# A change to a kernel

A Trainium2 kernel in raw Bass. Each change is traced through the code before it is run; then its result is given, and at the end why.

## The inputs

From the reference program:

~~~python
D_MODEL = 1024
BATCH = 1
SEQ = 512
DEPTH = 1
DEC_BATCH = 8
DEC_SEQ = 1
PAST_LEN = 4096
PAGE_SIZE = 128
D_MIX = D_MODEL
D_A = D_MIX // 4
W_A = 3
D_B = D_MIX // 4
W_B = 31
D_C = D_MIX // 2
H_C = 4
DK = D_C // H_C
DV = D_C // H_C
W_C = 4
CHUNK = 64
D_IN = 3 * D_A + 2 * D_B + 3 * D_C + D_C + 2 * H_C
N_GROUPS = 4
EXP_PER_GROUP = 8
N_EXPERTS = N_GROUPS * EXP_PER_GROUP
TOP_K = 2
D_EXPERT = D_MODEL // 4
EPS = 1e-6
kernel_name = 'hybrid_conv_conformer_gdn_hmoe_step'
_drawn_inputs = setup_inputs
def setup_inputs(seed: int = 0) -> dict:
    key = jax.random.key(seed)
    ks = jax.random.split(key, 26)
    def nrm(k, shape, scale):
        return jax.random.normal(k, shape, jnp.float32) * scale
    dt = jnp.exp(jax.random.uniform(ks[15], (DEPTH, H_C), jnp.float32, float(np.log(1e-3)), float(np.log(1e-1))))
    return {
        'x_prompt': nrm(ks[0], (BATCH, SEQ, D_MODEL), 1.0),
        'x_sample': nrm(ks[1], (DEC_BATCH, DEC_SEQ, D_MODEL), 1.0),
        'state_conv_a': nrm(ks[2], (DEPTH, DEC_BATCH, W_A - 1, D_A), 1.0),
        'state_conv_b': nrm(ks[3], (DEPTH, DEC_BATCH, W_B - 1, D_B), 0.5),
        'state_conv_qkv': nrm(ks[4], (DEPTH, DEC_BATCH, W_C - 1, 3 * D_C), 1.0),
        'state_delta': nrm(ks[5], (DEPTH, DEC_BATCH, H_C, DK, DV), 0.3),
        'norm1_g': 1.0 + nrm(ks[6], (DEPTH, D_MODEL), 0.02),
        'w_in': nrm(ks[7], (DEPTH, D_MODEL, D_IN), D_MODEL ** -0.5),
        'conv_a_w': nrm(ks[8], (DEPTH, W_A, D_A), W_A ** -0.5),
        'conv_b_w': nrm(ks[9], (DEPTH, W_B, D_B), W_B ** -0.5),
        'ln_b_g': 1.0 + nrm(ks[10], (DEPTH, D_B), 0.02),
        'ln_b_b': nrm(ks[11], (DEPTH, D_B), 0.02),
        'conv_c_w': nrm(ks[12], (DEPTH, W_C, 3 * D_C), W_C ** -0.5),
        'a_log': jnp.log(jax.random.uniform(ks[13], (DEPTH, H_C), jnp.float32, 1.0, 16.0)),
        'dt_bias': jnp.log(jnp.expm1(dt)),
        'o_norm_g': 1.0 + nrm(ks[14], (DEPTH, DV), 0.02),
        'w_out': nrm(ks[16], (DEPTH, D_MIX, D_MODEL), D_MIX ** -0.5),
        'norm2_g': 1.0 + nrm(ks[17], (DEPTH, D_MODEL), 0.02),
        'w_group': nrm(ks[18], (DEPTH, D_MODEL, N_GROUPS), D_MODEL ** -0.5),
        'w_router': nrm(ks[19], (DEPTH, N_GROUPS, D_MODEL, EXP_PER_GROUP), D_MODEL ** -0.5),
        'w_gate': nrm(ks[20], (DEPTH, N_EXPERTS, D_MODEL, D_EXPERT), D_MODEL ** -0.5),
        'w_up': nrm(ks[21], (DEPTH, N_EXPERTS, D_MODEL, D_EXPERT), D_MODEL ** -0.5),
        'w_down': nrm(ks[22], (DEPTH, N_EXPERTS, D_EXPERT, D_MODEL), D_EXPERT ** -0.5),
        'final_g': 1.0 + nrm(ks[23], (D_MODEL,), 0.02),
    }
def setup_inputs(seed=0):
    import zlib
    import numpy as np
    out = dict(_drawn_inputs(seed))
    spreads = {}
    factors = {'ln_b_g': 35.011,
     'ln_b_b': 14.004,
     'o_norm_g': 31.129,
     'final_g': 23.889,
     'norm2_g': 4.275}
    for name, (base, spread) in spreads.items():
        noise = np.random.default_rng([zlib.crc32(name.encode()), seed]).standard_normal(out[name].shape)
        drawn = base * np.exp(spread * noise) if base else spread * noise
        out[name] = __import__('jax').numpy.asarray(drawn.astype(out[name].dtype))
    for name, factor in factors.items():
        out[name] = (out[name] * factor).astype(out[name].dtype)
    return out
~~~

## The kernel

This version passes the check below. Parts that the changes do not touch are left out, as marked.

~~~python
from contextlib import ExitStack
import concourse.bass as bass
import numpy as np
from concourse import mybir
ALU = mybir.AluOpType
ACT = mybir.ActivationFunctionType
F32 = mybir.dt.float32
I32 = mybir.dt.int32
F32R = mybir.dt.float32r
AX_X = mybir.AxisListType.X
P = 128
D = 1024
KT = D // P
SEQ, NS = 512, 8
T = SEQ + NS
TT = SEQ // P
NT = TT + 1
ORDER = [TT] + list(range(TT))
HT = T // 2
DA = DB = 256
H = 4
# ... lines 22 to 45 left out
C_ID, C_UI, C_US, C_MN, C_ONE, C_LM = 0, 128, 256, 384, 512, 640
# ... lines 47 to 81 left out
def bcast(ap, n):
    return ap.unsqueeze(2).broadcast_to([ap.shape[0], ap.shape[1], n])
def build(nc, A, R):
    with ExitStack() as ctx:
        base = (nc.sbuf_base + 31) // 32 * 32
        class Region:
            def __init__(self, start, end):
                self.at, self.end = (start + 31) // 32 * 32, end
            def __call__(self, name, shape, dt=F32):
                n = 2 if dt == mybir.dt.bfloat16 else 4
                for d in shape[1:]:
                    n *= d
                t = nc.alloc_sbuf_tensor_at(name, shape, dt, offset=base + self.at)
                self.at += (n + 31) // 32 * 32
                assert self.at <= self.end, (name, self.at, self.end)
                return t
        def sem(name):
            return ctx.enter_context(nc.semaphore(name))
        h2d = nc.dram_tensor("h2_rows", [T, D], F32, kind="Internal").ap()
        tab = nc.dram_tensor("slot_table", [MAXROWS * NE, 1], I32, kind="Internal").ap()
        yd = nc.dram_tensor("expert_rows", [2 * T * 2, D // 2], F32, kind="Internal").ap()
        ps = ctx.enter_context(nc.psum_tensor("ps", [P, 8, 512], F32))
        K1 = 44064 + 256
        K2 = K1 + 55328
        K3 = K2 + 26208
        K4 = K3 + 16672
        K5 = (nc.sbuf_usable_end - base) // 32 * 32
# ... lines 109 to 114 stand in the diff
        parab = keep("parab", [P, 2, ROWS_AB])
        g1c = keep("g1c", [P, KT])
        wgt = keep("wgt", [P, 2, NT])
        pid = keep("pid", [P, 2, NT], I32)
        where = keep("where", [P, 2, NT], I32)
        graw = keep("graw", [P, NE // 2], I32)
        sraw = keep("sraw", [P, NE], I32)
        gidx = keep("gidx", [P, NE // 2], I32)
        sidx = keep("sidx", [P, NE], I32)
        idf = keep("idf", [P, 2, NE])
        more = keep("more", [1, NE], I32)
        moref = keep("moref", [1, 2, NE])
        ogc = keep("ogc", [P, 1])
        ogh = keep("ogh", [P, 1])
        epsc = keep("epsc", [P, 1])
        lnh = keep("lnh", [P, 2, 2])
        alog = keep("alog", [P, H])
        dtb = keep("dtb", [P, H])
        ss = keep("ss", [P, NT])
        rstd = keep("rstd", [P, NT])
        ba = keep("ba", [P, NT, 8])
        gw = keep("gw", [P, 10, NT, H])
        stq = keep("stq", [P, CQ, 27])
        sta = keep("sta", [P, 2, 2 + NS * 2])
        stp = keep("stp", [P, 2, WB - 1])
        small = keep("small", [P, CQ, NS])
        kq = keep("kq", [P, H, NS, 2])
        wr = keep("wr", [P, KT, NG + NE])
        nowhere = keep("nowhere", [P, MAXROWS * NE // P], I32)
        proj = Region(K1, K2)
# ... lines 145 to 147 left out
        at = [proj.at]
        wraw = [proj("wraw0", [P, KT, P])]
        late = Region(K1, K2)
        wout = late("wout", [P, KT, D])
        s0 = late("s0", [P, H, NS, P])
        g2b = late("g2b", [P, D])
        stb = Region(K5 - 1920, K5)("stb", [P, 2, NS * (WB - 1)])
        hT = Region(K2, K3)("hT", [P, KT, T])
        convd = Region(K2, K3)
        cv = [convd(f"cv{n}", [P, CV]) for n in range(CQ)]
        mixed = Region(K3, K4)
        yT = mixed("yT", [P, 8, T])
        first = Region(K4, K5 - 1920)
        at += [first.at + n * 4096 for n in range(WSLOTS - 1)]
        wraw += [first(f"wraw{s}", [P, KT, P]) for s in range(1, WSLOTS)]
        wlo = [Region(a, a + 4096)(f"wlo{s}", [P, KT, P], F32R) for s, a in enumerate(at)]
        raw = [first(f"raw{s}", [P, RAW]) for s in range(3)]
        begin = Region(first.at, first.at + 8704)
        hrow = [begin(f"hrow{s}", [P, KT, P]) for s in range(2)]
        silu = Region(first.at, first.at + 8704)
        th = [silu(f"th{s}", [P, CV]) for s in range(2)]
        sq = [silu(f"sq{s}", [P, CV]) for s in range(2)]
        first.at += 8704
# ... lines 171 to 174 left out
        convolved = Region(first.at, first.at + 6528)
# ... lines 176 to 178 left out
        gates = Region(K3 + 16 * T, K4)
# ... lines 180 to 188 left out
        delta = Region(K4, K5 - 1920)
# ... lines 190 to 201 left out
        AT = [delta(f"AT{z}", four) for z in range(2)]
        att = [delta(f"att{z}", four) for z in range(2)]
        BT = [[delta(f"BT{z}{s}", four) for s in range(2)] for z in range(2)]
        XX = [delta(f"XX{z}", [P, 2, TT, P]) for z in range(2)]
        vb = kb
        bsq = [delta(f"bsq{t}", [P, T]) for t in range(2)]
# ... lines 208 to 216 stand in the diff
        rowab2 = mix("rowab2", [18, DB])
        rowsb2 = mix("rowsb2", [120, 2, DB])
        rowb = mix("rowb", [WB - 1, DB])
        route = Region(K4, K5 - 49152)
        h2row = [route(f"h2row{s}", [P, KT, P]) for s in range(2)]
        h2T = route("h2T", [P, KT, P])
        tail = Region(K2 + 24576, K3)
# ... lines 224 to 226 left out
        sqj = route("sqj", [P, D], mybir.dt.bfloat16)
        eight = [route(f"eight{n}", [P, NT, NE]) for n in range(7)]
        wslots = [Region(a, a + 24576) for a in (K2, K5 - 49152, K5 - 24576, K1)]
        gu = [r(f"gu{n}", [P, 2, KT, F]) for n, r in enumerate(wslots)]
        wd = [r(f"wd{n}", [P, 2, D]) for n, r in enumerate(wslots)]
        moe = Region(K1 + 24576, K2)
        xg = [moe(f"xg{s}", [P, D]) for s in range(2)]
        xT = [moe(f"xT{s}", [P, KT, P]) for s in range(2)]
        ysb = [moe(f"ysb{s}", [P, D // 2]) for s in range(4)]
        yk = [Region(a, a + 8192)(f"yk{i}", [P, 2, D]) for i, a in enumerate(
            (K2, K2 + 8192, K5 - 49152, K5 - 49152 + 8192, K5 - 24576))]
        fsq = Region(K2 + 16384, K3)("fsq", [P, D])
        moe2 = Region(K3, K4)
# ... lines 240 to 247 left out
        yo = moe2("yo", [P, D // 2])
        otok = [moe2(f"otok{s}", [P, 1], I32) for s in range(2)]
        osid = moe2("osid", [P, 1], I32)
        further = Region(K4, K5 - 49152)
# ... lines 252 to 255 left out
        xo = [further(f"xo{s}", [CAP, D]) for s in range(2)]
        sfin = late("sfin", [P, H, P])
        nG, eGc, sc1, sc3, gdif, kds = (gw[:, n] for n in (2, 3, 4, 5, 6, 8))
        ident = cst[:, C_ID:C_ID + P]
# ... lines 260 to 267 left out
        def tokens(i):
            return slice(i * P, min((i + 1) * P, T))
        x_in = [sem(f"x_in{i}") for i in range(NT)]
        g1_in = sem("g1_in")
        consts_in, rows_in, small_in = sem("consts_in"), sem("rows_in"), sem("small_in")
# ... lines 273 to 288 left out
        states_ready, states_out = sem("states_ready"), sem("states_out")
# ... lines 290 to 307 left out
        finals_out = sem("finals_out")
        s0_in, wout_in = sem("s0_in"), sem("wout_in")
        ds_vec, ds_prod, ds_act, ds_row, ds_rowed, ds_diag = (
            sem("ds_vec"), sem("ds_prod"), sem("ds_act"), sem("ds_row"), sem("ds_rowed"), sem("ds_diag"))
        s0_decayed, s0_outer, s0_ready = sem("s0_decayed"), sem("s0_outer"), sem("s0_ready")
# ... lines 313 to 315 left out
        wout_done, x1_ready, x1_squared, r2_ready = sem("wout_done"), sem("x1_ready"), sem("x1_squared"), sem("r2_ready")
# ... lines 317 to 319 left out
        tab_written, slots_in, idx_ready = sem("tab_written"), sem("slots_in"), sem("idx_ready")
# ... lines 321 to 372 left out
        def _(sp):
            xp = A["x_prompt"].rearrange("o (i p) d -> (o i) p d", p=P)
            w_in_cols = A["w_in"].rearrange("o (p c) e -> (o p) c e", c=KT)
# ... lines 376 to 382 left out
            sp.dma_start(x[0:NS, TT, :], A["x_sample"].rearrange("b o d -> (b o) d")).then_inc(x_in[TT], 16)
            sp.dma_start(g1c[:, :], A["norm1_g"].rearrange("o (p c) -> (o p) c", c=KT)).then_inc(g1_in, 16)
            sp.dma_start(cst[:, :], A["consts"]).then_inc(consts_in, 16)
            for n in range(WSLOTS):
                load_tile(n)
            for dst, src in (
                (rowq[0:WC, :], A["conv_c_w"][0]),
                (rowq[WC:ROWS_Q, :], A["state_conv_qkv"].rearrange("o b j e -> (o b j) e")),
                (rowab[0:WB, :], A["conv_b_w"][0]),
                (rowab[LNG:LNG + 1, :], A["ln_b_g"]),
                (rowab[LNB:LNB + 1, :], A["ln_b_b"]),
                (rowab[CAW:STA, :], A["conv_a_w"][0]),
                (rowab[STA:ROWS_AB, :], A["state_conv_a"].rearrange("o b j e -> (o b j) e")),
                (rowsb[:, :, :], A["state_conv_b"].rearrange("o (a b) j e -> (o b j) a e", a=2)),
            ):
                sp.dma_start(dst, src).then_inc(rows_in, 16)
            for dst, src in (
                (wba[:, :, :], w_in_cols[:, :, 3328:3336]),
# ... lines 401 to 407 stand in the diff
                load_tile(n)
            w_router = A["w_router"][0]
            sp.dma_start(wr[:, :, 0:NG], A["w_group"].rearrange("o (p c) g -> (o p) c g", c=KT)).then_inc(wr_in, 16)
            for g in range(NG):
                sp.dma_start(wr[:, :, NG + g * EG:NG + (g + 1) * EG], w_router[g].rearrange("(p c) e -> p c e", c=KT)).then_inc(
                    wr_in, 16)
            sp.wait_ge(cleared, 3)
            sp.dma_start(tab.rearrange("(p n) o -> p (n o)", p=P), nowhere[:, :]).then_inc(slots_in, 16)
# ... lines 416 to 418 left out
            for h in range(H):
                sp.dma_start(s0[:, h], A["state_delta"][0, :, h].rearrange("b k v -> k b v")).then_inc(s0_in, 16)
            sp.dma_start(wout[:, :, :], A["w_out"].rearrange("o (k p) d -> (o p) k d", p=P)).then_inc(wout_in, 16)
            sp.dma_start(g2b[:, :], A["norm2_g"].broadcast_to([P, D])).then_inc(wout_in, 16)
            w_gu = [A[n].rearrange("o e (p c) f -> (o e) p c f", c=KT) for n in ("w_gate", "w_up")]
            w_down = A["w_down"].rearrange("o e (c p) d -> (o e) p c d", c=2)
            def load_expert(e, u):
                for n in range(2):
                    sp.dma_start(gu[u][:, n], w_gu[n][bass.ds(e, 1)].rearrange("o p c f -> (o p) c f")).then_inc(weights_in[u], 16)
                sp.dma_start(wd[u][:, :, :], w_down[bass.ds(e, 1)].rearrange("o p c d -> (o p) c d")).then_inc(weights_in[u], 16)
# ... lines 429 to 431 left out
            load_expert(1, 1)
            sp.dma_start(R["d_p"][0, 0].rearrange("h k v -> k h v"), sfin[:, :, :]).then_inc(finals_out, 16)
            sp.wait_ge(finals_out, 16)
            sp.wait_ge(states_ready, 5)
            for dst, src in (
                (R["cq_p"][0, 0], rowq2[0:3, :]),
                (R["cq_s"].rearrange("o b j e -> (o b j) e"), rowq2[3:27, :]),
                (R["ca_p"][0, 0], rowab2[0:2, :]),
                (R["ca_s"].rearrange("o b j e -> (o b j) e"), rowab2[2:18, :]),
                (R["cb_p"][0, 0], rowb[:, :]),
                (R["cb_s"].rearrange("o (a b) j e -> (o b j) a e", a=2), rowsb2[:, :, :]),
            ):
# ... lines 444 to 460 stand in the diff
            slots = tab.rearrange("(r e) o -> r (e o)", e=NE)[0:CAP]
            sp.dma_start(graw[0:CAP, :], slots[:, 0:NE // 2]).then_inc(slots_in, 16)
            sp.dma_start(graw[CAP:P, :], slots[:, NE // 2:NE]).then_inc(slots_in, 16)
            for half in range(2):
                sp.dma_start(sraw[half * CAP:(half + 1) * CAP, :], slots[:, :]).then_inc(slots_in, 16)
            for s in range(2):
                sp.wait_ge(h2_stored[s], 16 * ((NT + 1 - s) // 2))
            sp.wait_ge(logits_done, NT)
# ... lines 469 to 474 stand in the diff
                    load_expert(ROUND * it + u, u)
            sp.wait_ge(moe_done, 1)
            yrows = yd.rearrange("(r b) d -> r (b d)", b=2)
            for i in range(NT):
                n = rows(i)
                for k in range(2):
                    sp.dma_start(yk[i][0:n, k, :], yrows[k * T + ORDER[i] * P:k * T + ORDER[i] * P + n]).then_inc(x_in[i], 16)
            for i in range(NT):
                n = rows(i)
                sp.wait_ge(fin_ready, i + 1)
                dst = R["y_p"][0, tokens(ORDER[i]), :] if n == P else R["y_s"].rearrange("b o d -> (b o) d")
                sp.dma_start(dst, x[0:n, ORDER[i], :]).then_inc(finals_out, 16)
            sp.wait_ge(finals_out, (H + 1 + NT) * 16)
        @block.scalar
        def _(act):
# ... lines 490 to 502 left out
            copy(ss[:, :], ss[:, :], ACT.Sqrt, scale=1.0 / D, bias=epsc[:, :]).then_inc(x_squared, 1)
# ... lines 504 to 510 left out
                round_tokens(i)
                if i < WSLOTS - 1:
                    round_weights(i)
            def decays():
                act.wait_ge(ba_done, 1)
                act.wait_ge(cleared, 4)
# ... lines 517 to 523 stand in the diff
                copy(gw[:, 3, :, :], gw[:, 2, :, :], ACT.Exp, scale=-1.0).then_inc(g_scalar, 1)
                act.wait_ge(g_vector, 2)
                copy(gw[:, 5, :, :], gw[:, 4, :, :], ACT.Ln).then_inc(g_scalar, 1)
            def cumulated():
                act.wait_ge(g_summed, 1)
                act.wait_ge(g_ready, 2)
                copy(nG[:, 0:TT], ps[:, 7, 0:TT * H].rearrange("p (i h) -> p i h", h=H), ACT.Copy, scale=-1.0).then_inc(g_cols, 1)
                copy(eGc[:, 0:TT], ps[:, 7, 0:TT * H].rearrange("p (i h) -> p i h", h=H), ACT.Exp).then_inc(g_cols, 1)
            def evacuate(n):
# ... lines 533 to 542 left out
                elif n < ZG:
# ... lines 544 to 556 left out
                    copy(dst[:, WC - 1 + SEQ:RAW].rearrange("p (b j) -> p b j", j=WC)[:, :, WC - 1:WC],
                         sample.unsqueeze(2), ACT.Copy).then_inc(z_evac, 1)
# ... lines 559 to 619 left out
            def beside_level(hp, n):
# ... lines 621 to 624 left out
                if hp == 0 and n == 4:
                    act.wait_ge(b_pe, 2)
                    for half in range(2):
                        ins = copy(bsq[0][:, half * HT:(half + 1) * HT], ps[:, 3 + 4 * half, 0:HT], ACT.Sqrt, scale=1.0 / DB,
# ... lines 629 to 681 left out
            copy(srow[:, 0, :], ps[0:NS, 4, :], ACT.Copy).then_inc(ds_rowed, 1)
            copy(srow[:, 1, :], ps[0:NS, 5, :], ACT.Copy).then_inc(ds_rowed, 1)
# ... lines 684 to 689 left out
            copy(rowq2[:, 0:8 * P].rearrange("p (a b) -> p a b", a=2), ps[0:27, 6:8, :], ACT.Copy).then_inc(states_ready, 1)
            act.wait_ge(rows_turned, 5)
            copy(rowq2[:, 8 * P:], ps[0:27, 6, :], ACT.Copy).then_inc(states_ready, 1)
            copy(rowab2[:, :], ps[0:18, 7, 0:DB], ACT.Copy).then_inc(states_ready, 1)
            copy(rowb[:, :], ps[0:WB - 1, 7, DB:2 * DB], ACT.Copy).then_inc(states_ready, 1)
            act.wait_ge(rows_turned, 6)
            copy(rowsb2[:, :, :].rearrange("p a b -> p (a b)"), ps[0:120, 6, :], ACT.Copy).then_inc(states_ready, 1)
            def square_x1(i):
# ... lines 698 to 706 left out
                copy(ss[0:n, i:i + 1], ss[0:n, i:i + 1], ACT.Sqrt, scale=1.0 / D, bias=epsc[0:n, :]).then_inc(x1_squared, 1)
# ... lines 708 to 751 left out
            def xT_out(j, s):
                act.wait_ge(xg_turned, j + 1)
                copy(xT[s][:, :, :], ps[:, 6:8, :].rearrange("p b (c t) -> p (b c) t", t=P), ACT.Copy).then_inc(xT_ready, 1)
            def tanh_gate(e, s):
                act.wait_ge(up_done, e + 1)
                copy(gth[s][:, :], ps[:, s, 0:P], ACT.Tanh, scale=0.5).then_inc(up_tanh, 1)
# ... lines 758 to 763 stand in the diff
                n = rows(i)
                act.wait_ge(fin_added, 2 * i + 2)
                if i:
                    act.wait_ge(x1_squared, 2 * (NT + i))
                copy(fsq[0:n, :], x[0:n, ORDER[i], :], ACT.Square, accum_out=ss[0:n, i:i + 1]).then_inc(x1_squared, 1)
                act.wait_ge(x1_squared, 2 * (NT + i) + 1)
                copy(ss[0:n, i:i + 1], ss[0:n, i:i + 1], ACT.Sqrt, scale=1.0 / D, bias=epsc[0:n, :]).then_inc(x1_squared, 1)
        @block.gpsimd
        def _(pool):
# ... lines 773 to 788 left out
            def glu():
                pool.wait_ge(z_evac, ZA)
                for t in range(2):
                    for out, c in ((ub[t][:, WB - 1:], slice(0, SEQ)), (usb[:, t, :, WB - 1], slice(SEQ, T))):
# ... lines 793 to 801 left out
            def mix_a(t, step):
                parts = ((slice(0, SEQ), lambda j: ua[t][:, j:j + SEQ]), (slice(SEQ, T), lambda j: uas[:, t, :, j]))
# ... lines 804 to 852 left out
            for h in range(H):
                nc.gpsimd.tensor_tensor(s0[:, h], s0[:, h], bcast(sb[:, 2, h * NS:(h + 1) * NS], P), ALU.mult).then_inc(s0_decayed, 1)
            pool.wait_ge(oscaled, H)
            nc.gpsimd.memset(L[:, :, :], 0.0).then_inc(cleared, 1)
            pool.wait_ge(slots_in, 16)
# ... lines 858 to 937 left out
        def _(vec):
# ... lines 939 to 946 left out
            def evacuate_h(i):
# ... lines 948 to 950 left out
                nc.vector.tensor_tensor(hT[:, :, tokens(i)], ps[:, b:b + 2, :].rearrange("p b (c t) -> p (b c) t", t=P)[:, :, 0:n],
                                        bcast(g1c[:, :], n), ALU.mult).then_inc(hT_ready, 1)
# ... lines 953 to 967 left out
            )):
                vec.wait_ge(rows_turned, n + 1)
                if n == 2:
                    for t in range(2):
                        link(nc.vector.tensor_copy(dst[:, t], src[:, t]))
                    nc.vector.tensor_scalar(lnh[:, :, :], parab[:, :, LNG:LNB + 1], 0.5, None, ALU.mult).then_inc(params_ready, 1)
# ... lines 974 to 980 stand in the diff
            vec.wait_ge(ba_ready, 2)
            link(nc.vector.tensor_tensor(gw[:, 6], ba[:, :, 4:8], rows_of(dtb[:, :]), ALU.add))
            stt(out=gw[:, 2], in0=gw[:, 6], scalar=-1.0, in1=gw[:, 6], op0=ALU.mult, op1=ALU.max).then_inc(g_vector, 1)
            vec.wait_ge(g_scalar, 3)
            nc.vector.tensor_scalar(gw[:, 4], gw[:, 3], 1.0, None, ALU.add).then_inc(g_vector, 1)
# ... lines 986 to 993 left out
            for t in range(2):
                link(nc.vector.tensor_tensor(sprod[:, :, :], usb[:, t, :, :],
                                             parab[:, t, 0:WB].unsqueeze(1).broadcast_to([P, NS, WB]), ALU.mult))
# ... lines 997 to 1062 left out
            def mask(n):
                return cst[:, C_LM + n * P:C_LM + (n + 1) * P].unsqueeze(1).broadcast_to([P, TT, P])
            def over_chunks(ap):
                return ap.unsqueeze(1).broadcast_to([P, TT, P])
            tt = nc.vector.tensor_tensor
            def beside_level(hp, n):
                if hp == 0 and n == 2:
                    vec.wait_ge(b_pe, 1)
                    vec.wait_ge(b_conved, 2 * WB)
                    for t in range(2):
                        for half in range(2):
                            y = yT[:, 2 + t, half * HT:(half + 1) * HT]
                            ins = stt(out=y, in0=ps[:, 3 + 4 * half, 0:HT], scalar=-1.0 / DB, in1=y, op0=ALU.mult, op1=ALU.add)
                        ins.then_inc(b_vec, 1)
                if hp == 0 and n >= 5:
                    vec.wait_ge(b_act, 3)
                    half = slice((n - 5) * HT, (n - 4) * HT)
                    nc.vector.reciprocal(bsq[1][:, half], bsq[0][:, half]).then_inc(b_vec, 1)
                if hp == 1 and n == 1:
# ... lines 1082 to 1084 left out
                    for j, slot in enumerate((7, 1)):
                        tt(dg[:, j], bcast(gw[0:NS, slot, TT, :], NS), ident[0:NS, 0:NS].unsqueeze(1).broadcast_to([NS, H, NS]),
# ... lines 1087 to 1111 left out
            for hp in range(2):
                pairs = [(z, 2 * hp + z, 4 * z) for z in range(2)]
                for z, h, B in pairs:
                    if hp:
                        vec.wait_ge(o_done, both(z, hp))
                    nc.vector.tensor_copy(grep[z][:, :, :], bcast(gw[:, 7, 0:TT, h], P)).then_inc(rep_ready, 1)
                    nc.vector.tensor_copy(brep[z][:, :, :], bcast(gw[:, 1, 0:TT, h], P)).then_inc(rep_ready, 1)
# ... lines 1119 to 1124 left out
                for z, h, B in pairs:
# ... lines 1126 to 1130 left out
                    tt(XX[z][:, 1], over_chunks(ident), BT[z][0][:, :, :], ALU.subtract).then_inc(XT0_ready, 1)
# ... lines 1132 to 1141 left out
                for z, h, B in pairs:
                    vec.wait_ge(rows_done, both(z, hp + 1))
                    tt(kbG[z][:, :, :], bank(B), bcast(sc1[:, 0:TT, h], P), ALU.mult).then_inc(rows_scaled, 1)
                    tt(kd[z][:, :, :], bank(B), bcast(kds[:, 0:TT, h], P), ALU.mult).then_inc(rows_scaled, 1)
                    tt(vb[z][:, :, :], bank(B + 1), bcast(sc3[:, 0:TT, h], P), ALU.mult).then_inc(rows_scaled, 1)
# ... lines 1147 to 1173 left out
            nc.vector.reciprocal(rno[:, 1, :], rno[:, 0, :]).then_inc(onorm_ready, 1)
            vec.wait_ge(ds_vec, 8)
            for n in range(H):
                vec.wait_ge(ospread, n + 1)
                o = cv[8 + n][:, 0:T].rearrange("p (a b) -> p a b", a=2)
                b = (2, 4)[n % 2]
# ... lines 1180 to 1196 stand in the diff
                n = rows(i)
                vec.wait_ge(wout_done, i + 1)
                if n == P:
                    xi = x[0:n, ORDER[i], :].rearrange("p (a b) -> p a b", a=2)
                    ins = tt(xi, xi, ps[0:n, 2 * (i % 2):2 * (i % 2) + 2, :], ALU.add)
                else:
                    for g in range(4):
# ... lines 1204 to 1211 stand in the diff
                if i >= 2:
                    vec.wait_ge(h2_turned, i - 1)
                    vec.wait_ge(h2_stored[i % 2], 16 * (i // 2))
# ... lines 1215 to 1224 stand in the diff
            total = other
            def over_tiles(column, width, count):
                return cst[:, column:column + width].unsqueeze(1).broadcast_to([P, count, width])
            def first_of(hit, index, onehot, iota):
                link(ts(hit, hit, -99.0, 99.0, ALU.mult, ALU.add))
                link(tt(hit, hit, iota, ALU.add))
                link(reduce(index, hit, AX_X, ALU.min))
                link(tt(onehot, iota, bcast(index, NE), ALU.is_equal))
            def choose(start, end):
                r, count = slice(start, end), end - start
# ... lines 1235 to 1238 left out
                link(tt(g4[:, 0, r], gl, bcast(ns[:, 0, r], NG), ALU.subtract))
                link(tt(g4[:, 2, r], gl, bcast(ns[:, 0, r], NG), ALU.is_equal))
# ... lines 1241 to 1243 left out
                link(tt(m[:, r], over_tiles(C_GI, NE, count), bcast(ns[:, 3, r], NE), ALU.is_equal))
# ... lines 1245 to 1248 left out
                link(tt(hit[:, r], m[:, r], bcast(ns[:, 6, r], NE), ALU.is_equal))
# ... lines 1250 to 1252 left out
                link(tt(hit[:, r], m[:, r], bcast(ns[:, 7, r], NE), ALU.is_equal))
                first_of(hit[:, r], ns[:, 9, r], two[:, r], iota)
                link(tt(chosen[:, r], one[:, r], two[:, r], ALU.add))
                tt(chosen[:, r], chosen[:, r], bcast(cst[:, C_TILE + start:C_TILE + end], NE), ALU.mult).then_inc(routed, 1)
                tt(ns[:, 4, r], ns[:, 7, r], ns[:, 6, r], ALU.subtract).then_inc(rt_vec, 1)
            def place(start, end):
                r, count = slice(start, end), end - start
# ... lines 1260 to 1284 left out
                link(tt(moref[:, 0, :], moref[:, 0, :], moref[:, 1, :], ALU.add))
            nc.vector.tensor_copy(more[:, :], moref[:, 0, :]).then_inc(routed, 1)
            vec.wait_ge(rt_act, 2)
            link(reduce(ns[:, 1], g4[:, 1], AX_X, ALU.add))
            link(nc.vector.reciprocal(ns[:, 2], ns[:, 1]))
            link(ts(ns[:, 10], ns[:, 5], 1.0, None, ALU.add))
# ... lines 1291 to 1296 stand in the diff
            tt(gidx[:, :], idf[:, 0, 0:NE // 2], idf[:, 1, 0:NE // 2], ALU.add).then_inc(idx_ready, 1)
            vec.wait_ge(idx_ready, 1)
            link(nc.vector.tensor_copy(idf[:, 0, :], sraw[:, :]))
            ts(sidx[:, :], idf[:, 0, :], 2.0, cst[:, C_HALF:C_HALF + 1], ALU.mult, ALU.add).then_inc(idx_ready, 1)
            slot_of, past = (t[:, :, :].rearrange("p a b -> p (a b)") for t in oidf)
            link(nc.vector.tensor_copy(slot_of, oraw[:, :, :].rearrange("p a b -> p (a b)")))
# ... lines 1303 to 1305 left out
            count_groups(vec, "vec")
# ... lines 1307 to 1338 left out
                    vec.wait_ge(x_in[i], 16 + 2 * 16)
                    if k:
                        vec.wait_ge(fin_added, 2 * i + 1)
                    stt(out=x[0:n, ORDER[i], :], in0=yk[i][0:n, k, :], scalar=wgt[0:n, k, i:i + 1], in1=x[0:n, ORDER[i], :], op0=ALU.mult,
                        op1=ALU.add).then_inc(fin_added, 1)
            def finish(i):
# ... lines 1345 to 1350 stand in the diff
            for i in range(NT + 1):
                if i < NT:
                    add_rows(i)
                if i >= 1:
                    finish(i - 1)
        @block.tensor
        def _(pe):
            mm = nc.tensor.matmul
            turn = nc.tensor.transpose
            pe.wait_ge(consts_in, 16)
            for i in range(NT):
# ... lines 1362 to 1365 left out
                for c in range(KT):
                    last = turn(ps[:, 2 * (i % 2) + c // 4, c % 4 * P:c % 4 * P + n], hrow[i % 2][0:n, c, :], ident[0:n, 0:n])
                last.then_inc(h_turned, 1)
            pe.wait_ge(rows_in, 8 * 16)
            for n in range(CQ):
                last = turn(ps[:, 4, n * ROWS_Q:(n + 1) * ROWS_Q], rowq[:, n * P:(n + 1) * P], ident[0:ROWS_Q, 0:ROWS_Q])
            last.then_inc(rows_turned, 1)
            for t in range(2):
                last = turn(ps[:, 5, t * ROWS_AB:(t + 1) * ROWS_AB], rowab[:, t * P:(t + 1) * P], ident[0:ROWS_AB, 0:ROWS_AB])
            last.then_inc(rows_turned, 1)
            for t in range(2):
                for a in range(2):
                    last = turn(ps[:, 6, (2 * t + a) * 120:(2 * t + a + 1) * 120], rowsb[:, a, t * P:(t + 1) * P],
# ... lines 1379 to 1385 stand in the diff
                    for c in range(KT):
                        last = mm(ps[0:n, 7, i * 8:(i + 1) * 8], hT[:, c, tokens(i)], wba[:, c, :], start=c == 0, stop=c == KT - 1)
                last.then_inc(ba_done, 1)
            def project(n):
                s = n % WSLOTS
# ... lines 1391 to 1395 left out
                for half, (lo, hi) in enumerate(((0, 256), (256, T))):
# ... lines 1397 to 1399 left out
                    for c in range(KT):
                        for j, (weights, h) in enumerate(parts):
                            last = mm(ps[:, 2 * (n % 2) + half, 0:hi - lo], weights[:, c, :], h[:, c, lo:hi],
                                      start=c == 0 and j == 0, stop=c == KT - 1 and j == len(parts) - 1)
                last.then_inc(z_done, 1)
            def sum_squares(m):
# ... lines 1406 to 1411 left out
                for half in range(2):
                    last = mm(ps[0:8, 4 + half, 0:HC], column(j % 4), sq[j % 2][:, half * HC:(half + 1) * HC], start=j % 4 == 0,
                              stop=j % 4 == 3)
                last.then_inc(sums_done, 1)
            def spread_norm(j):
# ... lines 1417 to 1421 left out
                for half in range(2):
                    last = mm(ps[:, 6 + half, 0:HC], select(j % 4), rn[:, 1, half * HC:(half + 1) * HC], start=True, stop=True)
                last.then_inc(norms_spread, 1)
            for n in range(NZ + 4):
# ... lines 1426 to 1429 left out
                if n == ZQ - 1:
                    pe.wait_ge(g_ready, 2)
                    mm(ps[:, 7, 0:TT * H], incl, gw[:, 7, 0:TT, :], start=True, stop=True).then_inc(g_summed, 1)
# ... lines 1433 to 1436 left out
            def beside_level(hp, n):
# ... lines 1438 to 1440 left out
                if hp == 0 and n in (1, 3):
# ... lines 1442 to 1445 left out
                    for half in range(2):
                        c = slice(half * HT, (half + 1) * HT)
                        for t in range(2):
                            last = mm(ps[:, 3 + 4 * half, 0:HT], ones, yT[:, 2 + t, c] if n == 1 else bsq[t][:, c],
                                      start=t == 0, stop=t == 1)
                    last.then_inc(b_pe, 1)
                if hp == 1 and n == 2:
                    pe.wait_ge(ds_vec, 3)
                    mm(ps[:, 7, 0:H * NS], ones, sb[:, 0, :], start=True, stop=True).then_inc(ds_prod, 1)
                    mm(ps[:, 7, 2 * H * NS:4 * H * NS], ones[0:NS, :], dg[:, :, :, :].rearrange("p a b c -> p (a b c)"), start=True,
                       stop=True).then_inc(ds_prod, 1)
                if hp == 1:
# ... lines 1458 to 1460 left out
                    for j in range(6 * (n - 1), min(6 * n, H * NS)):
                        last = mm(ps[:, 3, 2 * j:2 * j + 2], s0[:, j // NS, j % NS, :], kq[:, j // NS, j % NS, :], start=True, stop=True)
                    if n == LEVELS - 1:
                        last.then_inc(ds_prod, 1)
            def four_products(bank, left, right, **flags):
                for i in range(TT):
                    last = mm(ps[:, bank, i * P:(i + 1) * P], left(i), right(i), start=True, stop=True)
                return last
            for hp in range(2):
                pairs = [(z, 2 * hp + z, 4 * z) for z in range(2)]
                chunk = [lambda t, i: t[:, i * P:(i + 1) * P]][0]
                for z, h, B in pairs:
# ... lines 1473 to 1479 left out
                    four_products(B + 1, lambda i: brep[z][:, i, :], lambda i: ident).then_inc(spread, 1)
                for z, h, B in pairs:
# ... lines 1482 to 1487 left out
                    for i in range(TT):
                        turn(ps[:, B, i * P:(i + 1) * P], chunk(k, i), ident)
                    for i in range(TT):
                        last = turn(ps[:, B + 1, i * P:(i + 1) * P], chunk(v, i), ident)
                    last.then_inc(rows_done, 1)
                for z, h, B in pairs:
                    pe.wait_ge(XT0_ready, both(z, hp + 1))
                    for i in range(TT):
                        last = turn(ps[:, B + 2, i * P:(i + 1) * P], XX[z][:, 1, i, :], ident)
# ... lines 1497 to 1520 left out
                for i in range(TT):
                    for z, h, B in pairs:
                        pv = ps[:, B + 3, i * P:(i + 1) * P]
                        last = mm(pv, XX[z][:, 1, i, :], vb[z][:, i, :], start=True, stop=i == 0)
                        if i:
# ... lines 1526 to 1528 left out
                            last = mm(pv, wT[z][:, i, :], S[z][(i - 1) % 2][:, :], start=False, stop=True)
                        last.then_inc(vn_done, 1)
                    for z, h, B in pairs:
                        pe.wait_ge(vn_ready, both(z, TT * hp + i + 1))
                        mm(ps[:, B, i * P:(i + 1) * P], kd[z][:, i, :], vn[z][:, i, :], start=True, stop=True).then_inc(S_done, 1)
                        po = ps[:, B + 1, i * P:(i + 1) * P]
                        if i:
                            if i == 1:
                                pe.wait_ge(qG_ready, both(z, hp + 1))
                            mm(po, S[z][(i - 1) % 2][:, :], qG[z][:, i, :], start=True, stop=False)
                        last = mm(po, vn[z][:, i, :], att[z][:, i, :], start=i == 0, stop=True)
# ... lines 1540 to 1545 left out
            for h in range(H):
                turn(ps[0:NS, 4, h * P:(h + 1) * P], sb[:, 5, h * NS:(h + 1) * NS], ident)
            for h in range(H):
                last = turn(ps[0:NS, 5, h * P:(h + 1) * P], kq[:, h, :, 0], ident)
            last.then_inc(ds_row, 1)
            for n in range(H):
                pe.wait_ge(osq_ready, n + 1)
                for half in range(2):
                    last = mm(ps[0:8, 2 + half, 0:HT], column(n), osq[n % 2][:, half * HT:(half + 1) * HT],
                              start=n == 0, stop=n == H - 1)
                last.then_inc(osum_done, 1)
            for n in range(8):
                last = turn(ps[0:27, 6 + n // 4, n % 4 * P:(n % 4 + 1) * P], stq[:, n, :], ident)
            last.then_inc(rows_turned, 1)
            pe.wait_ge(states_ready, 1)
            for n in range(8, CQ):
                turn(ps[0:27, 6, n % 4 * P:(n % 4 + 1) * P], stq[:, n, :], ident)
            for t in range(2):
                turn(ps[0:18, 7, t * P:(t + 1) * P], sta[:, t, :], ident)
                last = turn(ps[0:WB - 1, 7, DB + t * P:DB + (t + 1) * P], stp[:, t, :], ident)
# ... lines 1566 to 1568 left out
            for n in range(H):
                if n >= 2:
                    pe.wait_ge(oscaled, n - 1)
                for half in range(2):
                    last = mm(ps[:, (2, 4)[n % 2] + half, 0:HT], select(n), rno[:, 1, half * HT:(half + 1) * HT], start=True, stop=True)
                last.then_inc(ospread, 1)
            pe.wait_ge(states_ready, 2)
            for a in range(2):
                for t in range(2):
                    last = turn(ps[0:120, 6, a * DB + t * P:a * DB + (t + 1) * P], stb[:, t, a * 120:(a + 1) * 120], ident)
            last.then_inc(rows_turned, 1)
            pe.wait_ge(wout_in, 32)
# ... lines 1581 to 1592 stand in the diff
                    if k >= 4:
                        pe.wait_ge(oscaled, k - 3)
                    for g in range(4):
                        last = mm(ps[32 * g:32 * g + NS, 0, 0:D // 4], yT[:, k, tokens(TT)],
                                  wout[:, k, g * D // 4:(g + 1) * D // 4], start=k == 0, stop=k == KT - 1)
                last.then_inc(wout_done, 1)
            def out_project(i, half):
                if half == 0 and i >= 2:
                    pe.wait_ge(x1_ready, i - 1)
                for k in range(KT):
                    last = mm(ps[:, 2 * (i % 2) + half, :], yT[:, k, tokens(ORDER[i])], wout[:, k, half * 512:(half + 1) * 512],
                              start=k == 0, stop=k == KT - 1)
                if half:
                    last.then_inc(wout_done, 1)
            def turn_h2(i):
# ... lines 1608 to 1611 left out
                for c in range(KT):
                    last = turn(ps[:, 4 + c // 4, c % 4 * P:c % 4 * P + n], h2row[i % 2][0:n, c, :], ident[0:n, 0:n])
                last.then_inc(h2_turned, 1)
            def logits(i):
# ... lines 1616 to 1620 left out
                for c in range(KT):
                    last = mm(ps[0:n, 6, i * (NG + NE):(i + 1) * (NG + NE)], h2T[:, c, 0:n], wr[:, c, :], start=c == 0,
                              stop=c == KT - 1)
                last.then_inc(logits_done, 1)
            def count_pairs(start, end):
                pe.wait_ge(routed, 1 if start == 0 else 4)
                pe.wait_ge(x1_ready, NT - 1)
                picked = eight[4][:, start:end, :].rearrange("p a b -> p (a b)")
# ... lines 1629 to 1649 stand in the diff
                pe.reg_mov(r, 0)
            pe.wait_ge(routed, 7)
            def halves(bank, left, right, steps, width):
                for c in range(steps):
                    for g in range(2):
                        last = mm(ps[g * CAP:(g + 1) * CAP, bank, 0:width], left(c), right(c, g), start=c == 0, stop=c == steps - 1)
# ... lines 1656 to 1666 left out
            def pe_round(it, first, last):
                for u in range(ROUND):
# ... lines 1669 to 1673 left out
                    if u == 0 or (u == 2 and not last):
# ... lines 1675 to 1678 left out
                        for c in range(KT):
                            ins = turn(ps[:, 6 + c // 4, c % 4 * P:(c % 4 + 1) * P], xg[s][:, c * P:(c + 1) * P], ident)
                        ins.then_inc(xg_turned, 1)
                    pe.wait_ge(act_ready, e + 1)
                    turn(ps[:, 2, 0:P], gact[u % 2][:, :], ident).then_inc(act_turned, 1)
                    pe.wait_ge(aT_ready, e + 1)
                    down(u, 4 + u % 2, aT[u % 2]).then_inc(down_done, 1)
                    def body(g, done, needed):
                        pe.wait_ge(m_rows[u % 2], pe.snap(slot_groups[u % 2]) * 16 + 16)
                        pe.reg_add(slot_groups[u % 2], slot_groups[u % 2], 1)
                        for c in range(KT):
                            out, part = ps[:, 3, c * CAP:(c + 1) * CAP], xo[u % 2][:, c * P:(c + 1) * P]
                            if c == 0:
                                mm(out, part, ident[0:CAP, 0:CAP], start=True, stop=True)
                            else:
                                ins = turn(out, part, ident[0:CAP, 0:CAP])
# ... lines 1695 to 1698 left out
                        turn(ps[:, 3, 0:P], oact[:, :], ident).then_inc(m_pe, 1)
# ... lines 1700 to 1704 left out
            for c in range(KT):
                last = turn(ps[:, 6 + c // 4, c % 4 * P:(c % 4 + 1) * P], xg[0][:, c * P:(c + 1) * P], ident)
            last.then_inc(xg_turned, 1)
            rounds(pe, pe_round)
OUTS = {
    "y_p": (1, SEQ, D), "y_s": (NS, 1, D),
    "ca_p": (1, 1, WA - 1, DA), "cb_p": (1, 1, WB - 1, DB), "cq_p": (1, 1, WC - 1, CQ * P), "d_p": (1, 1, H, P, P),
    "ca_s": (1, NS, WA - 1, DA), "cb_s": (1, NS, WB - 1, DB), "cq_s": (1, NS, WC - 1, CQ * P), "d_s": (1, NS, H, P, P),
}
def kernel(**inputs):
# ... lines 1715 to 1719 left out
    A = {name: nc.dram_tensor(name, a.shape, mybir.dt.from_np(a.dtype), kind="ExternalInput").ap() for name, a in arrays.items()}
    R = {name: nc.dram_tensor(name + "_out", shape, F32, kind="ExternalOutput").ap() for name, shape in OUTS.items()}
    build(nc, A, R)
    got = run_bass_kernel_spmd(nc, [arrays], core_ids=[0]).results[0]
    return tuple(got[name + "_out"] for name in OUTS)
~~~

## The check

Each version is built for the chip and then run in the instruction-level simulator with its race detector on. The run must end, and the outputs must be finite and agree with the reference within bounds. A version can fail by a data race, a semaphore race, a deadlock, NaN or inf, wrong values, a read of memory that it has not written, or a refusal by the build. The simulator fills memory that was never written with NaN and refuses most reads of bytes that still belong to an earlier tile.

## Change 1, to the kernel above

~~~diff
--- before.py
+++ after.py
@@ -109,6 +109,7 @@
         keep = Region(0, K1)
         x = keep("x", [P, NT, D])
         cst = keep("cst", [P, C_END])
+        gfb_at = keep.at
         gfb = keep("gfb", [P, D])
         sb = Region(keep.at, keep.at + 1024)("sb", [P, 8, H * NS])
         parq = keep("parq", [P, CQ, ROWS_Q])
@@ -208,9 +209,9 @@
         dg = delta("dg", [NS, 2, H, NS])
         kqs = delta("kqs", [P, H * NS, 2])
         mix = Region(K4, K5 - 49152)
-        samples = Region(K5 - 24576, K5)
-        srow = samples("srow", [NS, 2, H * P])
-        vnd = samples("vnd", [NS, NS, P])
+        srow = nc.alloc_sbuf_tensor_at("srow", [NS, 2, H * P], F32, offset=base + gfb_at)
+        spare = Region(K4 - 4096, K4)
+        vnd = [spare(f"vnd{half}", [NS, NS // 2, P]) for half in range(2)]
         osq = [mix(f"osq{s}", [P, T]) for s in range(2)]
         rno = mix("rno", [8, 2, T])
         rowq2 = mix("rowq2", [27, CQ * P])
@@ -401,7 +402,6 @@
                 (ogc[:, :], A["o_norm_g"].rearrange("o p -> p o")),
                 (alog[:, :], A["a_log"].broadcast_to([P, H])),
                 (dtb[:, :], A["dt_bias"].broadcast_to([P, H])),
-                (gfb[:, :], A["final_g"].unsqueeze(0).broadcast_to([P, D])),
             ):
                 sp.dma_start(dst, src).then_inc(small_in, 16)
             for n in range(WSLOTS, NZ):
@@ -444,17 +444,12 @@
                 sp.dma_start(dst, src).then_inc(states_out, 16)
             sp.wait_ge(oscaled, 4)
             load_expert(0, 0)
+            load_expert(2, 2)
             for i in range(NT):
                 n = rows(i)
-                if 1 <= i <= H:
-                    sp.wait_ge(s0_ready, 2 * i)
-                    sp.dma_start(R["d_s"][0, :, i - 1].rearrange("b k v -> k b v"), s0[:, i - 1]).then_inc(finals_out, 16)
-                if i == H:
-                    load_expert(2, 2)
                 sp.wait_ge(h2_ready, i + 1)
                 sp.dma_start(h2d[ORDER[i] * P:ORDER[i] * P + n, :], h2row[i % 2][0:n].rearrange("t c p -> t (c p)")).then_inc(
                     h2_stored[i % 2], 16)
-            sp.wait_ge(finals_out, (H + 1) * 16)
             sp.wait_ge(wout_done, NT)
             load_expert(3, 3)
             sp.wait_ge(tab_written, 2 * NT * 16)
@@ -469,6 +464,11 @@
             for half in range(2):
                 sp.dma_start(oraw[half * CAP:(half + 1) * CAP], tab.rearrange("(g r e) o -> r g (e o)", r=CAP, e=NE)[:, 1:]).then_inc(
                     slots_in, 16)
+            for h in range(H):
+                sp.wait_ge(s0_ready, 2 * h + 2)
+                sp.dma_start(R["d_s"][0, :, h].rearrange("b k v -> k b v"), s0[:, h]).then_inc(finals_out, 16)
+            sp.wait_ge(s0_outer, 2 * H)
+            sp.dma_start(gfb[:, :], A["final_g"].unsqueeze(0).broadcast_to([P, D])).then_inc(wout_in, 16)
             with sp.Fori(1, ROUNDS) as it:
                 for u in range(ROUND):
                     sp.wait_ge(expert_done, ROUND * (it - 1) + u + 1)
@@ -517,7 +517,7 @@
                 copy(ba[:, 0:TT, :], ps[:, 7, 0:TT * 8].rearrange("p (i e) -> p i e", e=8), ACT.Copy).then_inc(ba_ready, 1)
                 copy(ba[0:NS, TT, :], ps[0:NS, 7, TT * 8:NT * 8], ACT.Copy).then_inc(ba_ready, 1)
                 act.wait_ge(ba_ready, 2)
-                act.wait_ge(small_in, 5 * 16)
+                act.wait_ge(small_in, 4 * 16)
                 copy(gw[:, 0, :, :], ba[:, :, 0:4], ACT.Exp, scale=-1.0).then_inc(g_scalar, 1)
                 copy(gw[:, 9, 0, :], alog[:, :], ACT.Exp).then_inc(g_scalar, 1)
                 act.wait_ge(g_vector, 1)
@@ -758,6 +758,7 @@
             def act_T(e, s):
                 act.wait_ge(act_turned, e + 1)
                 copy(aT[s][:, :], ps[:, 2, 0:P], ACT.Copy).then_inc(aT_ready, 1)
+            act.wait_ge(finals_out, (H + 1) * 16)
             xT_out(0, 0)
             rounds(act, act_round)
             for i in range(NT):
@@ -974,7 +975,7 @@
                 else:
                     nc.vector.tensor_copy(dst, src).then_inc(params_ready, 1)
                 vec.wait_ge(params_ready, n + 1)
-            vec.wait_ge(small_in, 5 * 16)
+            vec.wait_ge(small_in, 4 * 16)
             link(nc.vector.tensor_scalar(ogh[:, :], ogc[:, :], 0.5, None, ALU.mult))
             def rows_of(ap):
                 return ap.unsqueeze(1).broadcast_to([P, NT, H])
@@ -1180,17 +1181,17 @@
                 link(stt(out=o, in0=o, scalar=ogh[:, :], in1=ps[:, b:b + 2, 0:HT], op0=ALU.mult, op1=ALU.mult))
                 tt(yT[:, 4 + n, :], yT[:, 4 + n, :], cv[8 + n][:, 0:T], ALU.mult).then_inc(oscaled, 1)
             vec.wait_ge(ds_rowed, 2)
-            def spread_values(h):
+            def spread_values(h, half):
                 if h >= 1:
-                    vec.wait_ge(s0_outer, 2 * h)
-                tt(vnd[:, :, :], srow[:, 0, h * P:(h + 1) * P].unsqueeze(1).broadcast_to([NS, NS, P]), bcast(ident[0:NS, 0:NS], P),
-                   ALU.mult).then_inc(ds_diag, 1)
+                    vec.wait_ge(s0_outer, 2 * h + half - 1)
+                samples = slice(NS // 2 * half, NS // 2 * (half + 1))
+                tt(vnd[half][:, :, :], srow[:, 0, h * P:(h + 1) * P].unsqueeze(1).broadcast_to([NS, NS // 2, P]),
+                   bcast(ident[0:NS, samples], P), ALU.mult).then_inc(ds_diag, 1)
             def add_outer(h, half):
                 vec.wait_ge(s0_outer, 2 * h + half + 1)
                 vec.wait_ge(s0_decayed, h + 1)
                 s = s0[:, h, 4 * half:4 * half + 4].rearrange("p b v -> p (b v)")
-                tt(s, s, ps[:, 7, :], ALU.add).then_inc(s0_ready, 1)
-            spread_values(0)
+                tt(s, s, ps[:, 4 + half, :], ALU.add).then_inc(s0_ready, 1)
             vec.wait_ge(wout_in, 32)
             vec.wait_ge(states_out, 6 * 16)
             def add_mixers(i):
@@ -1204,8 +1205,6 @@
                         xi = x[0:n, ORDER[i], g * D // 4:(g + 1) * D // 4]
                         ins = tt(xi, xi, ps[32 * g:32 * g + n, 2 * (i % 2), 0:D // 4], ALU.add)
                 ins.then_inc(x1_ready, 1)
-                if i < H:
-                    add_outer(i, 0)
                 vec.wait_ge(x1_squared, 2 * i + 2)
                 nc.vector.reciprocal(rstd[0:n, i:i + 1], ss[0:n, i:i + 1]).then_inc(r2_ready, 1)
                 vec.wait_ge(r2_ready, i + 1)
@@ -1215,10 +1214,6 @@
                 stt(out=h2row[i % 2][0:n].rearrange("t c p -> t p c"), in0=x[0:n, ORDER[i], :].rearrange("t (p c) -> t p c", c=KT),
                     scalar=rstd[0:n, i:i + 1], in1=g2b[0:n, :].rearrange("t (p c) -> t p c", c=KT), op0=ALU.mult,
                     op1=ALU.mult).then_inc(h2_ready, 1)
-                if i < H:
-                    add_outer(i, 1)
-                if i + 1 < H:
-                    spread_values(i + 1)
             ts = nc.vector.tensor_scalar
             reduce = nc.vector.tensor_reduce
             m, other, hit, one, chosen, two, rank = (eight[n] for n in range(7))
@@ -1291,6 +1286,14 @@
             link(nc.vector.reciprocal(ns[:, 11], ns[:, 10]))
             link(tt(wgt[:, 0], ns[:, 11], ns[:, 2], ALU.mult))
             link(tt(wgt[:, 1], wgt[:, 0], ns[:, 5], ALU.mult))
+            vec.wait_ge(wout_done, NT)
+            spread_values(0, 0)
+            spread_values(0, 1)
+            for h in range(H):
+                for half in range(2):
+                    add_outer(h, half)
+                    if h + 1 < H:
+                        spread_values(h + 1, half)
             vec.wait_ge(slots_in, 7 * 16)
             link(nc.vector.tensor_copy(idf[:, 0, 0:NE // 2], graw[:, :]))
             link(ts(idf[:, 1, 0:NE // 2], idf[:, 0, 0:NE // 2], float(T), -float(T), ALU.is_ge, ALU.mult))
@@ -1345,6 +1348,8 @@
                 n = rows(i)
                 vec.wait_ge(x1_squared, 2 * (NT + i) + 2)
                 nc.vector.reciprocal(rstd[0:n, i:i + 1], ss[0:n, i:i + 1]).then_inc(r2_ready, 1)
+                if i == 0:
+                    vec.wait_ge(wout_in, 48)
                 vec.wait_ge(r2_ready, NT + i + 1)
                 stt(out=x[0:n, ORDER[i], :], in0=x[0:n, ORDER[i], :], scalar=rstd[0:n, i:i + 1], in1=gfb[0:n, :], op0=ALU.mult,
                     op1=ALU.mult).then_inc(fin_ready, 1)
@@ -1379,7 +1384,7 @@
                                 ident[0:120, 0:120])
             last.then_inc(rows_turned, 1)
             def project_scalars():
-                pe.wait_ge(small_in, 5 * 16)
+                pe.wait_ge(small_in, 4 * 16)
                 pe.wait_ge(hT_ready, NT)
                 for i in range(NT):
                     n = P if i < TT else NS
@@ -1581,12 +1586,10 @@
             pe.wait_ge(a_mixed, 2)
             pe.wait_ge(yb_ready, 2)
             def outer(h, half):
-                pe.wait_ge(ds_diag, h + 1)
-                if h == half == 0:
-                    pe.wait_ge(states_ready, 5)
-                if 2 * h + half:
-                    pe.wait_ge(s0_ready, 2 * h + half)
-                mm(ps[:, 7, :], srow[:, 1, h * P:(h + 1) * P], vnd[:, 4 * half:4 * half + 4, :], start=True,
+                pe.wait_ge(ds_diag, 2 * h + half + 1)
+                if h:
+                    pe.wait_ge(s0_ready, 2 * h + half - 1)
+                mm(ps[:, 4 + half, :], srow[:, 1, h * P:(h + 1) * P], vnd[half][:, :, :], start=True,
                    stop=True).then_inc(s0_outer, 1)
             def out_project_samples():
                 for k in range(KT):
@@ -1629,21 +1632,18 @@
                 mm(ps[:, 2, 0:(end - start) * NE], cst[:, C_US:C_US + P], picked, start=True, stop=True)
                 mm(ps[:, 3, 0:(end - start) * NE], ones, picked, start=True, stop=True).then_inc(ranked, 1)
             out_project_samples()
-            outer(0, 0)
-            outer(0, 1)
             for i in range(1, NT):
                 out_project(i, 0)
-                if i < H:
-                    outer(i, 0)
                 turn_h2(i - 1)
                 logits(i - 1)
                 out_project(i, 1)
-                if i < H:
-                    outer(i, 1)
             count_pairs(0, SPLIT)
             turn_h2(NT - 1)
             logits(NT - 1)
             count_pairs(SPLIT, NT)
+            for h in range(H):
+                for half in range(2):
+                    outer(h, half)
             count_groups(pe, "pe")
             slot_groups = [pe.alloc_register(f"slot_groups{s}") for s in range(2)]
             for r in slot_groups:
~~~

### Trace

1. The hunks, in the diff's order.
 - `gfb_at` records the offset of `gfb`.
 - `srow` moves onto the `gfb` bytes. `vnd` becomes two halves at K4-4096..K4. Region `samples` goes.
 - `gfb` leaves the `small_in` list.
 - sp: `load_expert(2, 2)` moves up, and the `d_s` stores and the `finals_out` 80 wait leave the token loop.
 - sp: the `d_s` stores and the `gfb` load (on `wout_in`) are added before `Fori`.
 - act: `small_in` 4*16, plus a new `finals_out` wait before `xT_out(0, 0)`.
 - vec: `small_in` 4*16; `spread_values` per half; `add_outer` reads bank 4+half; both move behind the routing weights. `finish` waits `wout_in` 48.
 - pe: `small_in` 4*16; `outer` uses banks 4 and 5, loses the `states_ready` 5 wait and moves behind the last `count_pairs`.

2. `srow` bytes. [8, 2, 512] F32 is 4096 bytes per partition and `gfb` [P, 1024] is 4096, so it fits exactly. `sb` starts after `gfb`. With the early load gone, the first write there is ACT's copy before `ds_rowed`; vec reads after `ds_rowed, 2`. PE reads `srow[:, 1]` after `ds_diag` 1, which vec raises after that wait.

3. Can the `gfb` load hit live `srow`? sp waits `s0_outer, 2 * H` = 8. The eighth outer waited `ds_diag` 8, so all eight vec reads and all PE reads are finished. `finish(0)` waits `wout_in` 48 = 32 + 16 before reading `gfb`; later trips follow on the same engine. The printed waits for 32 (pe, vec) come before any `ds_diag`, hence before this DMA is issued, so its increment cannot meet them.

4. `small_in`: the remaining entries are `wba`, `ogc`, `alog` and `dtb`, four DMAs, 64. All three printed waits are 4*16. The count agrees.

5. `vnd` bytes. K1 = 44320, K2 = 99648, K3 = 125856, K4 = 142528. The halves start at 138432 (a multiple of 32), each 4*128*4 = 2048 bytes, ending at 142528 exactly. `yT` covers K3..K3+16640, so rows 6 and 7 of `yT` are hit. Their readers are the output projections; `vec.wait_ge(wout_done, NT)` stands before `spread_values(0, 0)`. The moe2 tiles share the region K3..K4: `yo`, `otok` and `osid` are for later rounds. The place of `oraw`, whose DMA is issued earlier, lies in left-out lines and cannot be settled here.

6. Shapes: `ident[0:NS, samples]` is [8, 4], broadcast to [8, 4, 128]; `srow` broadcasts to the same. For half = 1 the columns are 4..7 and `s0[:, h, 4:8]` receives the product, so indices match. The matmul has K = 8, M = 128, N = 512, one full bank. The vec add has one PSUM input and one SBUF input, which the PSUM page allows.

7. Handshake by numbers. Outer (h, half) is number 2h+half+1. Trip (0,0): `ds_diag` 1, no `s0_ready` wait. (0,1): `ds_diag` 2, bank 5. (1,0): `ds_diag` 3, `s0_ready` 1, which is the read of bank 4 by `add_outer(0, 0)`. (2,1): `ds_diag` 6, `s0_ready` 4, the read by add (1,1). (3,1): `ds_diag` 8, `s0_ready` 6. For vec, `spread_values(1, 0)` waits `s0_outer` 1 and (3,1) waits 6, the last reader of the same `vnd` half each time. Vec order spread 00, spread 01, add 00, spread 10, add 01, spread 11 never needs a later outer.

8. Does the removed `states_ready` 5 wait expose bank 6 or 7? `logits(0)` writes bank 6, which ACT read for `rowsb2`; the xg turns later write bank 7, read for `rowab2` and `rowb`. Vec waits `states_out, 6 * 16` before its mixer adds; sp issued those stores only after `states_ready, 5`. `h2_ready` follows that on vec. `turn_h2`'s wait on `h2_ready` is in left-out lines but unchanged, and its data need it. That chain covers both banks.

9. Banks 4 and 5 before the outers: `turn_h2(NT - 1)` filled them and `logits(NT - 1)` needs the evacuated `h2T`. Also `ds_diag` 1 comes after vec's routing work over all tokens. Banks 4 and 5 after: `down` writes them after `aT_ready`, which ACT gives only after its `finals_out` 80 wait, and sp reached 80 only past `s0_ready` 8. Reads and the next write are ordered.

10. `s0` lies at K1+32768..K1+49152. `xg` takes K1+24576..32768, `xT` ..40960, `ysb` ..49152. So `xT` and `ysb` reuse `s0`, while `wslots[3]` (K1..K1+24576) and `xg` only reuse `wout`. The new ACT wait stands before the first `xT` write; `ysb` follows `down_done`, which follows ACT's work. `finals_out` is 16 for `d_p` plus 64 for `d_s`, exactly 80; the `y` stores come after `moe_done`, so nothing else can satisfy the wait.

11. `load_expert(2, 2)` writes K5-24576..K5 after `states_ready` 5 and `oscaled` 4. `stb` there was turned for `rows_turned` 6 before `states_ready` 5. Delta tiles feed the head outputs, and the `kqs` and `dg` work ends before `ds_vec` 8, awaited by vec ahead of `oscaled`. The old `srow` and `vnd` no longer live there. Some delta accesses are in left-out lines.

12. Is there a cycle? Vec reaches `spread_values` after `ranked`, `routed` and `rt_act` work; PE's `count_pairs` precedes the outers. Pool raised `s0_decayed` ahead of its routing work. sp waits `tab_written`, loads the slots (seven `slots_in` increments) and only then waits `s0_ready`; vec waits `slots_in` after its adds, which need nothing from sp. ACT waits sp's stores with its `rt_act` work done. `count_groups` on pe and vec follows the outer block on both engines. No circle appears.

13. Forecast: no printed line yields a fault. The riskiest new access is the reuse of `s0` by `xT` under stores that now run late, closed by `act.wait_ge(finals_out, (H + 1) * 16)`; next is `vnd` over `yT`, closed by `vec.wait_ge(wout_done, NT)`. The remaining doubt is the unseen moe2 layout beside `vnd`. The version should pass.

Verdict before the run: it passes the check (chance of passing: 84 in 100).

### Result

The version passed the check. It also gave the right result on a Trainium2 chip.

## Why change 1 passed

A near version failed with a semaphore race:

~~~text
SemaphoreRace: SP (I-402) increments semaphore 220:slots_in from 112 to 128 and is not ordered after DVE (I-5178)'s wait for it >= 112, which can be met by SP (I-384) (incremented it to 32), SP (I-385) (incremented it to 48), SP (I-386) (incremented it to 64), SP (I-387) (incremented it to 80), SP (I-391) (incremented it to 96), SP (I-392) (incremented it to 112) and also by SP (I-385) (incremented it to 48), SP (I-386) (incremented it to 64), SP (I-387) (incremented it to 80), SP (I-391) (incremented it to 96), SP (I-392) (incremented it to 112) and this update: on hardware the wait may pass after either.
~~~

From that version to this one:

~~~diff
--- before.py
+++ after.py
@@ -469,5 +469,5 @@
                 sp.dma_start(R["d_s"][0, :, h].rearrange("b k v -> k b v"), s0[:, h]).then_inc(finals_out, 16)
             sp.wait_ge(s0_outer, 2 * H)
-            sp.dma_start(gfb[:, :], A["final_g"].unsqueeze(0).broadcast_to([P, D])).then_inc(slots_in, 16)
+            sp.dma_start(gfb[:, :], A["final_g"].unsqueeze(0).broadcast_to([P, D])).then_inc(wout_in, 16)
             with sp.Fori(1, ROUNDS) as it:
                 for u in range(ROUND):
@@ -1350,5 +1350,5 @@
                 nc.vector.reciprocal(rstd[0:n, i:i + 1], ss[0:n, i:i + 1]).then_inc(r2_ready, 1)
                 if i == 0:
-                    vec.wait_ge(slots_in, 8 * 16)
+                    vec.wait_ge(wout_in, 48)
                 vec.wait_ge(r2_ready, NT + i + 1)
                 stt(out=x[0:n, ORDER[i], :], in0=x[0:n, ORDER[i], :], scalar=rstd[0:n, i:i + 1], in1=gfb[0:n, :], op0=ALU.mult,
~~~

The place most easily broken is the completion count of the late `gfb` load. It is issued after `sp.wait_ge(s0_ready, 2 * h + 2)` and `sp.wait_ge(s0_outer, 2 * H)`. Vector does `vec.wait_ge(slots_in, 7 * 16)` only after its `add_outer` block, so neither wait orders the load after that one.

In the near version the load incremented `slots_in`. The message names SP (I-402) taking it from 112 to 128, unordered after DVE (I-5178)'s wait for 112. That wait could be met with one of the slot loads replaced by the new one.

Here the load uses `.then_inc(wout_in, 16)`. The printed waits for 32 on `wout_in` come earlier. The tensor engine passes its wait before `out_project_samples()`, Vector passes its own before `add_mixers`, and both precede the eighth outer. `s0_outer` at 8 therefore orders the load after both. `vec.wait_ge(wout_in, 48)` guards the read of `gfb` in `finish(0)`, and 48 needs all three loads.

The deciding rule is the message's: an increment that a wait does not count, but could be met by, must be ordered after that wait or after the increments that it counts. The Trainium skill's DMA page gives the chip reason: engines post their +1 independently, so two DMAs in flight on one semaphore can fill a count early. The near version on a chip: not run.

The trace in hindsight. The forecast was right. Step 3 decided it: it ordered the `gfb` load behind both printed waits for 32 and put the read behind 48. Step 12 has a miscount: "loads the slots (seven `slots_in` increments)". Six loads are issued there; the first increment belongs to the earlier `nowhere` store, and the message likewise lists six updates, from 32 to 112. The total of 112 stands. Step 1 also misplaces one line: the removed `sp.wait_ge(finals_out, (H + 1) * 16)` stood after the token loop, not in it. Nothing later in the trace depends on that. Steps 5, 8, 9, 11 and 12 rest in part on left-out lines: the place of `oraw`, the wait in `turn_h2`, the evacuation of `h2T`, some delta accesses and the `rt_act` work. The pass settles these doubts for the simulator, and the chip run gave the right result.

To carry over. When a DMA is moved later and given an existing semaphore, check that every wait on that semaphore for a lower count, or else the increments which that wait counts, are ordered before the DMA is issued, through the waits the issuing queue has already passed.
